# A change to a kernel

A Trainium2 kernel in Tile. Each change is traced through the code before it is run; then its result is given, and at the end why.

## The inputs

From the reference program:

~~~python
D_MODEL = 1024
BATCH = 1
SEQ = 512
DEPTH = 2
CTX_LEN = 256
GRID_W = 64
Q_BLOCK = 128
ROPE_BASE = 10000.0
HEAD_DIM = 64
N_BRANCH = 4
BRANCH_W = D_MODEL // N_BRANCH
MLA_HEADS = 4
MLA_Q_LORA = D_MODEL // 4
MLA_KV_LORA = D_MODEL // 8
MLA_NOPE = 64
MLA_ROPE = 32
MLA_V = 64
MLA_SCALE = (MLA_NOPE + MLA_ROPE) ** -0.5
RWKV_HEADS = 4
RWKV_N = 64
RWKV_DECAY_LORA = 64
RWKV_AAA_LORA = 64
RWKV_GN_EPS = 64e-5
RWKV_DECAY_SCALE = math.exp(-0.5)
RWKV_SPLITS = (BRANCH_W, BRANCH_W, BRANCH_W,
               RWKV_DECAY_LORA, RWKV_DECAY_LORA, RWKV_AAA_LORA, RWKV_AAA_LORA)
RWKV_SHIFT_W = sum(RWKV_SPLITS)
GQA_Q_HEADS = 4
GQA_KV_HEADS = 2
GQA_SCALE = HEAD_DIM ** -0.5
DIFF_HEADS = 4
DIFF_D = 32
DIFF_V = 64
DIFF_SCALE = DIFF_D ** -0.5
ALPHA = (2 * DEPTH) ** 0.25
BETA = (8 * DEPTH) ** -0.25
IN_W = sum(IN_SPLITS)
kernel_name = "hybrid_mla_rwkv7_gqa_diffattn_dit"
~~~

The reference program's inputs, by name, type and shape:

~~~text
x: float32 [1, 512, 1024]
c: float32 [1, 1024]
ctx: float32 [1, 256, 1024]
c_ctx: float32 [1024]
ada_w: float32 [2, 1024, 3072]
ada_b: float32 [2, 3072]
in_w: float32 [2, 1024, 7840]
mla_q_norm: float32 [2, 256]
mla_w_uq: float32 [2, 256, 384]
mla_kv_norm: float32 [2, 128]
mla_w_ukv: float32 [2, 128, 512]
rwkv_mu: float32 [2, 2, 1024]
rwkv_w0: float32 [2, 2, 256]
rwkv_w_up: float32 [2, 2, 64, 256]
rwkv_a0: float32 [2, 2, 256]
rwkv_a_up: float32 [2, 2, 64, 256]
rwkv_k_k: float32 [2, 256]
rwkv_k_a: float32 [2, 256]
rwkv_r_k: float32 [2, 256]
rwkv_gn_w: float32 [2, 256]
rwkv_gn_b: float32 [2, 256]
gqa_q_norm: float32 [2, 64]
gqa_k_norm: float32 [2, 64]
diff_lambda: float32 [2, 4, 32]
diff_subln: float32 [2, 64]
merge_b: float32 [2, 4096]
branch_w: float32 [2, 4, 256, 1024]
out_w: float32 [2, 1024, 1024]
ln_g: float32 [2, 1024]
ln_b: float32 [2, 1024]
~~~

## The kernel

This version passes the check below. Parts that the changes do not touch are left out, as marked.

~~~python
import math
from contextlib import ExitStack
import numpy as np
import concourse.bass as bass
import concourse.tile as tile
from concourse import mybir
from concourse._compat import with_exitstack
F32 = mybir.dt.float32
F32R = mybir.dt.float32r
I32 = mybir.dt.int32
BF16 = mybir.dt.bfloat16
AF = mybir.ActivationFunctionType
ALU = mybir.AluOpType
AX = mybir.AxisListType
DEPTH = 2
D = 1024
CTX = 256
LAT = 512
T = CTX + LAT
NT = T // 128
NCT = CTX // 128
GRID_W = 64
MLA_SCALE = 96 ** -0.5
GQA_SCALE = 64 ** -0.5
DIFF_SCALE = 32 ** -0.5
HALF_DECAY = 0.5 * math.exp(-0.5)
ALPHA = (2 * DEPTH) ** 0.25
GN_EPS = 64e-5
WCOLS = 1280
WBUFS = 5
NSLOT = (2, 2)
LEAD = (6, 1)
RATE = (1.0, 1.0)
FILL = ((0.8, 0.6, 1.0), (0.5, 0.4, 0.5))
QN = 256
GC = 2
def _cols():
# ... lines 38 to 46 left out
    b["wd"], b["ad"] = r(672 + 768, 128), r(672 + 896, 128)
    for i, o in enumerate((416, 1696, 2464, 3488)):
        b[f"og{i}"] = r(o, 256)
    for i in range(4):
# ... lines 51 to 53 left out
def _offsets():
    off, o = {}, 0
    for n, c in _cols().items():
        off[n] = (o, len(c))
        o += 8 * len(c) + (256 if n[:2] == "mg" else 0)
    return off, o
_PP = {}
# ... lines 61 to 65 left out
NPP = _o
_BC = {}
# ... lines 68 to 71 left out
NBC = _o
_BC_ATTN, _BC_RWKV = ("gqn", "gkn", "sub", "lam"), ("gnw", "gnb")
def _consts():
    c = {}
    row = np.repeat(np.arange(LAT // GRID_W), GRID_W).astype(np.float32)
    col = np.tile(np.arange(GRID_W), LAT // GRID_W).astype(np.float32)
# ... lines 78 to 101 left out
    c["sm0"] = np.tile(sm.reshape(1, 65 * GC), (128, 1))
# ... lines 103 to 109 left out
_ROPE = ("C64", "S64", "C32", "S32")
_ALWAYS = ("ident", "ones")
_MASKS = ("sm0", "sm1", "eye2", "gm0", "gm1") + tuple(f"lm{d}_{l}" for d in range(2) for l in range(6))
def _const_layout():
    lay, o = {}, 0
    c = _consts()
    groups = {"rope": _ROPE, "always": _ALWAYS, "masks": _MASKS,
              "rwkv": tuple(n for n in c if n not in _ROPE + _ALWAYS + _MASKS)}
    for g, names in groups.items():
        start = o
        for n in names:
            lay[n] = (g, o - start, c[n].shape[1])
            o += c[n].shape[1]
        groups[g] = (start, o - start, names)
    return lay, groups
def _prep(inp):
# ... lines 126 to 162 left out
    return {k: np.ascontiguousarray(v) for k, v in f.items()}
def run(gen):
    while True:
        try:
            next(gen)
        except StopIteration as e:
            return e.value
def beside(first, second, rate):
    due = 0.0
    for _ in first:
        due += rate
        while due >= 1:
            due -= 1
            next(second, None)
class _Kernel:
    def __init__(self, ctx, tc, a, out, tap):
# ... lines 179 to 181 left out
        pool = lambda name, bufs=1, **k: ctx.enter_context(tc.tile_pool(name=name, bufs=bufs, **k))
# ... lines 183 to 191 left out
    def t(self, pool, shape, tag, dt=F32, bufs=None):
        self.n += 1
        k = {} if bufs is None else {"bufs": bufs}
        return pool.tile(shape, dt, tag=tag, name=f"{tag}_{self.n}", **k)
    def tap(self, name, ap):
        if self.tap_fn is not None:
            self.tap_fn(self, name, ap)
    def psum(self, **tags):
        st = ExitStack()
        self.ps = {}
        for k, (banks, bufs) in tags.items():
            self.ps[k] = (banks, st.enter_context(
                self.tc.tile_pool(name=f"ps{k}{self.n}", bufs=bufs, space=bass.MemoryType.PSUM)))
        return st
    def with_bank(self, gen, tag):
        while True:
            keep, self.ps["A"] = self.ps["A"], self.ps[tag]
            try:
                next(gen)
            except StopIteration:
                return
            finally:
                self.ps["A"] = keep
            yield
    def P(self, tag):
        banks, pool = self.ps[tag]
        return self.t(pool, [128, banks, 512] if banks > 1 else [128, 512], "ps")
    def rsqrt(self, y, a, shape):
        v = self.nc.vector
        v.tensor_scalar(out=y.bitcast(I32), in0=a.bitcast(I32), scalar1=1, scalar2=None, op0=ALU.logical_shift_right)
        v.tensor_scalar(out=y.bitcast(I32), in0=y.bitcast(I32), scalar1=-1.0, scalar2=float(0x5F3759DF),
                        op0=ALU.mult, op1=ALU.add)
        u = self.t(self.sp, shape, "rsq", bufs=4)
        for _ in range(3):
            v.tensor_tensor(out=u, in0=y, in1=y, op=ALU.mult)
            v.scalar_tensor_tensor(out=u, in0=u, scalar=-0.5, in1=a, op0=ALU.mult, op1=ALU.mult)
            v.scalar_tensor_tensor(out=y, in0=u, scalar=1.5, in1=y, op0=ALU.add, op1=ALU.mult)
# ... lines 229 to 246 left out
    def mm3(self, outs, lh, ll, rh, rl, first, last):
        for p, (w, x) in enumerate(((lh, rh), (lh, rl), (ll, rh))):
            for o, s in outs:
                self.nc.tensor.matmul(o, lhsT=w, rhs=x[:, s] if s is not None else x,
                                      start=first and p == 0, stop=last and p == 2)
    def layer_norm_stats(self, st, eps):
        v = self.nc.vector
        mv = self.t(self.sp, [128, 2], "lnmv", bufs=4)
        v.bn_aggr(out=mv, in_=st)
        ve = self.t(self.sp, [128, 1], "lnve")
        v.tensor_scalar(out=ve, in0=mv[:, 1:2], scalar1=eps, scalar2=None, op0=ALU.add)
        rs = self.t(self.sp, [128, 1], "lnrs", bufs=4)
        self.rsqrt(rs, ve, [128, 1])
        return mv[:, 0:1], rs
# ... lines 261 to 274 left out
    def load_group(self, group, pool):
        lay, groups = _const_layout()
        o, n, names = groups[group]
        ct = self.t(pool, [128, n], "cst" + group, bufs=1)
        (self.nc.sync if group == "always" else self.nc.scalar).dma_start(out=ct, in_=self.a["cst"][:, o:o + n])
        for k in names:
            self.c[k] = ct[:, lay[k][1]:lay[k][1] + lay[k][2]]
    def load_masks(self, pool):
        lay, groups = _const_layout()
        o, n, names = groups["masks"]
        ct = self.t(pool, [128, n], "cstmasks", BF16, bufs=1)
        for i in range(0, n, 1024):
            raw = self.t(self.wp, [128, WCOLS], "wx", bufs=WBUFS)
            m = min(1024, n - i)
            self.nc.scalar.dma_start(out=raw[:, :m], in_=self.a["cst"][:, o + i:o + i + m])
            self.nc.scalar.activation(out=ct[:, i:i + m], in_=raw[:, :m], func=AF.Copy)
        for k in names:
            self.c[k] = ct[:, lay[k][1]:lay[k][1] + lay[k][2]]
    def layer_vectors(self, l):
        nc = self.nc
        pp = self.t(self.cp, [128, NPP], "pp", bufs=2)
        nc.sync.dma_start(out=pp, in_=self.a["pp"][l])
        return {k: pp[:, o:o + w] for k, (o, w) in _PP.items()}
    def load_rows(self, l, names, pool):
        a, b = _BC[names[0]][0], sum(_BC[names[-1]])
        bc = self.t(pool, [128, b - a], "bc", bufs=1)
        self.nc.scalar.dma_start(out=bc, in_=self.a["bc"][l][a:b].partition_broadcast(128))
        self.bc = {k: bc[:, _BC[k][0] - a:sum(_BC[k]) - a] for k in names}
    def new_ada(self):
        return self.t(self.cp, [128, 24, 2], "ada", bufs=2)
    def ada(self, l, ad, pp, pool, blocks, ahead=None):
        nc = self.nc
        for b in blocks:
            ps = self.P("A")
            for q in range(4):
                c = (b * 4 + q) * 1024
                if ahead is None:
                    yield from self.take_w()
                    w = self.t(self.wp, [128, WCOLS], "wx", bufs=WBUFS)
                else:
                    w = self.t(ahead[0], [128, 1024], "adaw", bufs=ahead[1])
                nc.sync.dma_start(out=w[:, :1024], in_=self.a["adaw"][l][:, c:c + 1024])
                for k in range(2):
                    nc.tensor.matmul(ps[:2], lhsT=self.cc[:, 2 * q + k], rhs=w[:, k * 512:k * 512 + 512],
                                     start=q == 0 and k == 0, stop=q == 3 and k == 1)
                self.wbusy = False
                yield
            row = self.t(pool, [128, 772], "rawsh", bufs=1)
            nc.scalar.activation(out=row[:2, :512], in_=ps[:2], func=AF.Copy)
            ps = self.P("A")
            for j in range(4):
                nc.tensor.transpose(ps[:, 2 * j:2 * j + 2], row[:2, j * 128:(j + 1) * 128], self.ident[:2, :2])
            yield
            for j in range(4):
                jj = 4 * b + j
                nc.vector.tensor_scalar(out=ad[:, jj], in0=ps[:, 2 * j:2 * j + 2], scalar1=pp["ada_b"][:, jj:jj + 1],
                                        scalar2=1.0 if jj < 16 and jj % 2 == 0 else 0.0, op0=ALU.add, op1=ALU.add)
    def gate_rows(self, ad, seg):
        nc = self.nc
        g = self.t(self.hp, [128, 1024], f"gate{seg}", bufs=1)
        for h in range(2):
            ps = self.P("A")
            for k in range(4):
                nc.tensor.matmul(ps[:, k * 128:k * 128 + 128], lhsT=ad[:, 16 + 4 * h + k, seg:seg + 1].to_broadcast([128, 128]),
                                 rhs=self.ident, start=True, stop=True)
            nc.scalar.activation(out=g[:, 512 * h:512 * h + 512], in_=ps, func=AF.Copy)
        return g
# ... lines 342 to 355 left out
    def normalise_all(self, xs, pool):
        nc, v = self.nc, self.nc.vector
        mv = self.t(pool, [128, NT, 2], "mv", bufs=1)
        for t, x in enumerate(xs):
            st = self.t(self.sp, [128, 2, 6], "lnst")
            for i in range(2):
# ... lines 362 to 366 left out
        v.scalar_tensor_tensor(out=nb, in0=mv[:, :, 0], scalar=-1.0, in1=r, op0=ALU.mult, op1=ALU.mult)
        for t, x in enumerate(xs):
            if t % 2:
                v.tensor_scalar(out=x, in0=x, scalar1=r[:, t:t + 1], scalar2=nb[:, t:t + 1], op0=ALU.mult, op1=ALU.add)
            else:
                nc.scalar.activation(out=x, in_=x, func=AF.Identity, scale=r[:, t:t + 1], bias=nb[:, t:t + 1])
    def make_xhat(self, d, xn, ad, mp):
        nc = self.nc
        m = self.t(mp, [128, T], "mt", bufs=3)
        for tt in self.parts(range(NT)):
            ps, w = self.tok_T(lambda t: xn[t][:, d * 128:(d + 1) * 128], 128, tt, "A")
# ... lines 378 to 393 left out
    def take_w(self):
        yield
        while self.wbusy:
            yield
        self.wbusy = True
    @staticmethod
    def cuts(mode):
        return {"even": [slice(0, 384), slice(384, T)], "seg": [slice(0, CTX), slice(CTX, T)], "lat": [slice(CTX, T)]}[mode]
# ... lines 402 to 418 left out
    def m_block(self, l, name, toks, use):
# ... lines 420 to 428 left out
        for i in range(0, len(toks), per):
            ps = self.P("A")
            tt = toks[i:i + per]
            for k, (hi, lo) in enumerate(pieces):
                for j, t in enumerate(tt):
                    s = slice(t * 128, t * 128 + 128)
                    for p, (x, w) in enumerate(((self.xh, hi), (self.xh, lo), (self.xl, hi))):
                        self.nc.tensor.matmul(ps[:, j * n:j * n + n], lhsT=x[k][:, s], rhs=w,
                                              start=k == 0 and p == 0 and j == 0,
                                              stop=k == 7 and p == 2 and j == len(tt) - 1)
                if k % 2 and k < 7:
                    yield
            for j, t in enumerate(tt):
                use(t, ps[:, j * n:j * n + n])
            if i + per < len(toks):
                yield
        self.wbusy = False
    def m_stream(self, l, name, toks, use):
# ... lines 447 to 457 left out
        for k0 in range(0, 8, kt):
            nk = min(kt, 8 - k0)
            hi, lo = self.w_split(self.a["inw"][l][:, off + k0 * n:off + (k0 + nk) * n], nk * n, eng=self.nc.vector)
            for k in range(k0, k0 + nk):
                c = slice((k - k0) * n, (k - k0) * n + n)
                for (ps, head, tail), t in zip(spots, toks):
                    s = slice(t * 128, t * 128 + 128)
                    for p, (x, w) in enumerate(((self.xh, hi), (self.xh, lo), (self.xl, hi))):
                        self.nc.tensor.matmul(ps, lhsT=x[k][:, s], rhs=w[:, c], start=k == 0 and p == 0 and head,
                                              stop=k == 7 and p == 2 and (tail or t == toks[-1]))
        for (ps, _, _), t in zip(spots, toks):
            use(t, ps)
    def scr(self, n):
        return self.t(self.ep, [128, T], "E")[:, :n]
    def rope(self, x, nh, n):
        v = self.nc.vector
        h = n // 2
        C = self.c[f"C{n}"].rearrange("p (t d) -> p t d", t=4)
        S = self.c[f"S{n}"].rearrange("p (t d) -> p t d", t=4)
        for a in range(0, 4, 2):
            xt = x[:, a:a + 2]
            bro = lambda ap: ap[:, a:a + 2].unsqueeze(2).to_broadcast([128, 2, nh, ap.shape[-1]])
            w = self.scr(2 * nh * n).rearrange("p (t h d) -> p t h d", t=2, h=nh)
            v.tensor_tensor(out=w[..., :h], in0=xt[..., h:], in1=bro(S[..., :h]), op=ALU.mult)
            v.tensor_tensor(out=w[..., h:], in0=xt[..., :h], in1=bro(S[..., h:]), op=ALU.mult)
            self.nc.gpsimd.tensor_tensor(out=xt, in0=xt, in1=bro(C), op=ALU.mult)
            v.tensor_tensor(out=xt, in0=xt, in1=w, op=ALU.add)
    def tok_T(self, src, n, toks, tag):
        ps = self.P(tag)
        for i, t in enumerate(toks):
            self.nc.tensor.transpose(ps[:n, i * 128:i * 128 + 128], src(t), self.ident)
        return ps[:n, :len(toks) * 128], slice(toks[0] * 128, (toks[-1] + 1) * 128)
    @staticmethod
    def parts(toks):
        return [p for p in ([t for t in toks if t < NCT], [t for t in toks if t >= NCT]) if p]
    def operand(self, src, n, toks, kind):
        nc = self.nc
        g = {"mla": 1, "gq": 2, "gk": 2, "dq": 3, "dk": 3}[kind]
        if g > 1:
            a, b = toks[0], toks[-1] + 1
            dup = self.t(self.ep, [128, T], "E").rearrange("p (t c) -> p t c", t=NT)
            nc.scalar.activation(out=dup[:, a:b, :g * n].rearrange("p t (g c) -> p t g c", g=g),
                                 in_=src(slice(a, b)).unsqueeze(2).to_broadcast([128, b - a, g, n]), func=AF.Copy)
            m = g * n
            src = lambda t: dup[:, t, :m]
        n *= g
        hi = self.t(self.qp, [128, T], "qk", F32R)
        lo = self.t(self.qp, [128, T], "qk", F32R) if kind in ("mla", "gq") else hi
        r = {"mla": slice(0, n), "gq": slice(0, n), "gk": slice(64, 128), "dq": slice(32, 64), "dk": slice(64, 96)}[kind]
        for tt in self.parts(toks):
            ps, s = self.tok_T(src, n, tt, "T")
            nc.scalar.activation(out=hi[:n, s], in_=ps, func=AF.Copy)
            nc.vector.tensor_tensor(out=lo[r, s], in0=ps[r], in1=hi[r, s].bitcast(F32), op=ALU.subtract)
            yield
        return (hi,) if lo is hi else (hi, lo)
    @staticmethod
    def halves(ap, like):
        return ap.rearrange("p (h c) -> p h c", h=2) if len(like.shape) == 3 else ap
    def scores(self, passes, t, den):
        nc = self.nc
        q = slice(t * 128, t * 128 + 128)
        ctx = t < NCT
        ps = self.P("S")
        sp = [(ps[:, 0, :CTX], slice(0, CTX))] if ctx else \
            [(ps[:, h, :384], slice(384 * h, 384 * h + 384)) for h in range(2)]
        for i, (qt, kt, n) in enumerate(passes):
            for o, s in sp:
                nc.tensor.matmul(o, lhsT=qt[:n, q], rhs=kt[:n, s], start=i == 0, stop=i == len(passes) - 1)
        v = ps[:, 0, :CTX] if ctx else ps[:, :, :384]
        nm = self.t(self.sp, [128, 1], "nmax", bufs=4)
        nc.vector.tensor_reduce(out=nm, in_=v, axis=AX.X if ctx else AX.XY, op=ALU.max, negate=True)
        e = self.t(self.ep, [128, T], "E")
        n = CTX if ctx else T
        nc.scalar.activation(out=self.halves(e[:, :n], v), in_=v, func=AF.Exp, bias=nm, accum_out=den)
        return e
    def values(self, es, den, tt, v2, O, col):
# ... lines 534 to 538 left out
        def turned(k0):
            pt = self.P("T")
            for k in range(g):
                for i, e in enumerate(es):
                    c = k * n + i * 128
                    nc.tensor.transpose(pt[:, c:c + 128], e[:, (k0 + k) * 128:(k0 + k) * 128 + 128], self.ident)
            hi = self.t(self.ep, [128, 512], "PH", F32R, bufs=2)
            lo = self.t(self.ep, [128, 512], "PL", F32R, bufs=2)
            nc.scalar.activation(out=hi, in_=pt, func=AF.Copy)
            nc.vector.tensor_tensor(out=lo, in0=pt, in1=hi.bitcast(F32), op=ALU.subtract)
            return hi, lo
# ... lines 550 to 572 left out
        yield
    def attention(self, qt, O, operands, score, v2):
        units = [range(t, t + QN // 128) for t in range(qt[0], NT, QN // 128)]
        ops, es, at = [], [], dict(scored=0, units=0, valued=0)
        def first():
            for h in range(4):
                while h > at["scored"] + 1:
                    yield
                ops.append((yield from operands(h)))
        def second():
            for h in range(4):
                while not ops:
                    yield
                op = ops.pop(0)
                for tt in units:
                    while at["units"] - at["valued"] >= 2:
                        yield
                    at["units"] += 1
                    den = self.t(self.sp, [128, len(tt)], "den", bufs=4)
                    e = []
                    for i, t in enumerate(tt):
                        e.append((yield from score(op, t, den[:, i:i + 1])))
                        yield
                    es.append((e, den, tt))
                at["scored"] += 1
        def third():
            for h in range(4):
                for _ in units:
                    while not es:
                        yield
                    yield from self.values(*es.pop(0), lambda k: v2(k, h), O, h * 64)
                    at["valued"] += 1
        gens = [third(), second(), first()]
        while gens:
            for g in list(gens):
                if next(g, 0) == 0:
                    gens.remove(g)
            yield
    def split_values(self, V2, t, src, nh, scale=None):
        nc = self.nc
        hi, lo = V2[:, t, :, :64], V2[:, t, :, 64:]
        if scale is None:
            nc.scalar.activation(out=hi, in_=src, func=AF.Copy)
            nc.vector.tensor_tensor(out=lo, in0=src, in1=hi.bitcast(F32), op=ALU.subtract)
        else:
            nc.scalar.activation(out=hi, in_=src, func=AF.Copy, scale=scale)
            nc.vector.scalar_tensor_tensor(out=lo, in0=src, scalar=scale, in1=hi.bitcast(F32),
                                           op0=ALU.mult, op1=ALU.subtract)
    def sum_sq(self, sqs, toks, mean, eps, scale, tag):
        nc = self.nc
        ps = self.P("A")
        for t in toks:
            for i, s in enumerate(sqs):
                nc.tensor.matmul(ps[:, t:t + 1], lhsT=s[:, t * 128:t * 128 + 128], rhs=self.c["ones"],
                                 start=i == 0, stop=i == len(sqs) - 1)
# ... lines 628 to 635 left out
    def latent(self, l, name, gain, lat, sq):
        nc = self.nc
        hi = self.t(self.qp, [128, T], "qk", F32R)
        lo = self.t(self.qp, [128, T], "qk", F32R)
        def use(ps, s):
            nc.scalar.activation(out=sq[:, s], in_=ps, func=AF.Square)
            nc.scalar.activation(out=hi[:, s], in_=ps, func=AF.Copy, scale=gain)
            nc.vector.scalar_tensor_tensor(out=lo[:, s], in0=ps, scalar=gain, in1=hi[:, s].bitcast(F32),
                                           op0=ALU.mult, op1=ALU.subtract)
        run(self.t_block(l, name, "lat" if lat else "even", use))
        return hi, lo
    def up_proj(self, w, n, hl, toks, use):
        nc = self.nc
        wh, wl = self.w_split(w, len(hl) * n)
        for t in toks:
            o = self.P("A")[:, :n]
            s = slice(t * 128, t * 128 + 128)
            for c, (h, lo) in enumerate(hl):
                ws = slice(c * n, c * n + n)
                for p, (x, ww) in enumerate(((h, wh), (h, wl), (lo, wh))):
                    nc.tensor.matmul(o, lhsT=x[:, s], rhs=ww[:, ws], start=c == 0 and p == 0,
                                     stop=c == len(hl) - 1 and p == 2)
            use(t, o)
    def mla_proj(self, l, qt, kr):
        nc = self.nc
        last = l == DEPTH - 1
        toks = range(NT)
        Qs = self.t(self.ap, [128, NT, 384], "Qs", bufs=1)
        Ks = self.t(self.ap, [128, NT, 384], "Ks", bufs=1).rearrange("p t (h c) -> p t h c", h=4)
        V2 = self.t(self.ap, [128, NT, 4, 128], "V2", F32R, bufs=1)
        sq = [self.scr(T) for _ in range(2)]
        ql = [self.latent(l, f"q{i}", self.pp["qn"][:, i:i + 1], last, sq[i]) for i in range(2)]
        rq = self.sum_sq(sq, qt, 256, 1e-6, MLA_SCALE, "rq")
        self.up_proj(self.a["wuq"][l], 384, ql, qt,
                     lambda t, o: nc.scalar.activation(out=Qs[:, t], in_=o, func=AF.Copy, scale=rq[:, t:t + 1]))
        sq = self.scr(T)
        kl = self.latent(l, "kv", self.pp["kvn"], False, sq)
        rk = self.sum_sq([sq], toks, 128, 1e-6, 1.0, "rkv")
        def use(t, o):
            o = o.rearrange("p (h c) -> p h c", h=4)
            nc.scalar.activation(out=Ks[:, t, :, :64], in_=o[..., :64], func=AF.Copy, scale=rk[:, t:t + 1])
            self.split_values(V2, t, o[..., 64:], 4, rk[:, t:t + 1])
        self.up_proj(self.a["wukv"][l], 512, [kl], toks, use)
        self.rope(Qs.rearrange("p t (h c) -> p t h c", h=4)[:, NCT:, :, 64:], 4, 32)
        self.rope(kr[:, NCT:].unsqueeze(2), 1, 32)
        nc.vector.tensor_copy(Ks[:, :, :, 64:], kr.unsqueeze(2).to_broadcast([128, NT, 4, 32]))
        return Qs, Ks, V2
    def mla_attn(self, qt, O, Qs, Ks, V2):
        def operands(h):
            q, ql = yield from self.operand(lambda t: Qs[:, t, h * 96:(h + 1) * 96], 96, qt, "mla")
            k, kl = yield from self.operand(lambda t: Ks[:, t, h], 96, range(NT), "mla")
            return [(q, k, 96), (q, kl, 96), (ql, k, 96)]
        return self.attention(qt, O, operands, self.score, lambda k, h: V2[:, k, h])
    def score(self, op, t, den):
        return self.scores(op, t, den)
        yield
    def head_rms(self, x, nh, toks, scale, eps):
        nc = self.nc
        k = len(toks)
        a, b = toks[0], toks[-1] + 1
        m = self.t(self.sp, [128, k * nh], "hm")
        for i in range(0, k, k // 2):
            n = k // 2 * nh
            sq = self.scr(n * 64)
            nc.scalar.activation(out=sq.rearrange("p (t c) -> p t c", t=k // 2), in_=x[:, a + i:a + i + k // 2], func=AF.Square)
            nc.vector.tensor_reduce(out=m[:, i * nh:i * nh + n], in_=sq.rearrange("p (h d) -> p h d", d=64), axis=AX.X, op=ALU.add)
        nc.vector.tensor_scalar(out=m, in0=m, scalar1=1.0 / 64, scalar2=eps, op0=ALU.mult, op1=ALU.add)
        r = self.t(self.sp, [128, k * nh], "hr", bufs=3)
        self.rsqrt(r, m, [128, k * nh])
        if scale != 1.0:
            nc.vector.tensor_scalar(out=r, in0=r, scalar1=scale, scalar2=None, op0=ALU.mult)
        return r
    def scale_heads(self, x, nh, toks, r, g, eng):
        a, b = toks[0], toks[-1] + 1
        shape = [128, b - a, nh, 64]
        xv = x[:, a:b].rearrange("p t (h d) -> p t h d", h=nh)
        r = r.rearrange("p (t h) -> p t h", h=nh).unsqueeze(3).to_broadcast(shape)
        self.nc.vector.tensor_tensor(out=xv, in0=xv, in1=r, op=ALU.mult)
        eng.tensor_tensor(out=xv, in0=xv, in1=self.bc[g].unsqueeze(1).unsqueeze(1).to_broadcast(shape), op=ALU.mult)
    def gkv_proj(self, l):
        nc = self.nc
        toks = range(NT)
        Ks = self.t(self.ap, [128, NT, 384], "Ks", bufs=1)[:, :, :128]
        V2 = self.t(self.ap, [128, NT, 4, 128], "V2", F32R, bufs=1)[:, :, :2]
        kr = self.t(self.ap, [128, NT, 32], "kr", bufs=1)
        def use(t, o):
            nc.vector.tensor_copy(kr[:, t], o[:, 256:])
            nc.scalar.activation(out=Ks[:, t], in_=o[:, :128], func=AF.Copy)
            self.split_values(V2, t, o[:, 128:256].rearrange("p (h d) -> p h d", h=2), 2)
        self.m_stream(l, "gkv", toks, use)
        r = self.head_rms(Ks, 2, toks, 1.0, 1e-6)
        self.scale_heads(Ks, 2, toks, r, "gkn", nc.vector)
        self.rope(Ks[:, NCT:].rearrange("p t (h d) -> p t h d", h=2), 2, 64)
        return Ks, V2, kr
    def gq_proj(self, l, qt):
        nc = self.nc
        Qs = self.t(self.ap, [128, NT, 384], "Qs", bufs=1)[:, :, :256]
        self.m_stream(l, "gq", qt, lambda t, o: nc.scalar.activation(out=Qs[:, t], in_=o, func=AF.Copy))
        r = self.head_rms(Qs, 4, qt, GQA_SCALE, 1e-6)
        self.scale_heads(Qs, 4, qt, r, "gqn", nc.vector)
        self.rope(Qs[:, NCT:].rearrange("p t (h d) -> p t h d", h=4), 4, 64)
        return Qs
    def gqa_attn(self, qt, O, Qs, Ks, V2):
        keys = {}
        def operands(h):
            kv = h // 2
            if h % 2 == 0:
                (keys[kv],) = yield from self.operand(lambda t: Ks[:, t, kv * 64:(kv + 1) * 64], 64, range(NT), "gk")
            q, ql = yield from self.operand(lambda t: Qs[:, t, h * 64:(h + 1) * 64], 64, qt, "gq")
            return [(q, keys[kv], 128), (ql, keys[kv], 128)]
        return self.attention(qt, O, operands, self.score, lambda k, h: V2[:, k, h // 2])
    def diff_proj(self, l, qt):
        nc = self.nc
        toks = range(NT)
        Qs = self.t(self.ap, [128, NT, 384], "Qs", bufs=1)[:, :, :256]
        Ks = self.t(self.ap, [128, NT, 384], "Ks", bufs=1)[:, :, :256]
        V2 = self.t(self.ap, [128, NT, 4, 128], "V2", F32R, bufs=1)
        self.m_stream(l, "dk", toks, lambda t, o: nc.scalar.activation(out=Ks[:, t], in_=o, func=AF.Copy))
        self.m_stream(l, "dq", qt, lambda t, o: nc.scalar.activation(out=Qs[:, t], in_=o, func=AF.Copy, scale=DIFF_SCALE))
        self.m_stream(l, "dv", toks, lambda t, o: self.split_values(V2, t, o.rearrange("p (h d) -> p h d", h=4), 4))
        for x in (Ks, Qs):
            self.rope(x[:, NCT:].rearrange("p t (h d) -> p t h d", h=8), 8, 32)
        return Qs, Ks, V2
    def diff_attn(self, l, qt, O, Qs, Ks, V2):
        nc = self.nc
        toks = range(NT)
        lam_init = 0.8 - 0.6 * math.exp(-0.3 * l)
        lm = self.bc["lam"].rearrange("p (a b d) -> p a b d", a=2, b=2)
        pr = self.t(self.sp, [128, 2, 32], "lmp")
        nc.vector.tensor_tensor(out=pr, in0=lm[:, :, 0], in1=lm[:, :, 1], op=ALU.mult)
        ls = self.t(self.sp, [128, 2], "lms")
        nc.vector.tensor_reduce(out=ls, in_=pr, axis=AX.X, op=ALU.add)
        nc.scalar.activation(out=ls, in_=ls, func=AF.Exp)
        nlam = self.t(self.sp, [128, 1], "nlam")
        nc.vector.tensor_tensor(out=nlam, in0=ls[:, 1:2], in1=ls[:, 0:1], op=ALU.subtract)
        nc.vector.tensor_scalar(out=nlam, in0=nlam, scalar1=-lam_init, scalar2=None, op0=ALU.add)
        def operands(h):
            ops = []
            for s in (2 * h, 2 * h + 1):
                (k,) = yield from self.operand(lambda t: Ks[:, t, s * 32:(s + 1) * 32], 32, toks, "dk")
                (q,) = yield from self.operand(lambda t: Qs[:, t, s * 32:(s + 1) * 32], 32, qt, "dq")
                ops.append([(q, k, 96)])
            return ops
        def score(ops, t, den):
            n = CTX if t < NCT else T
            e1 = self.scores(ops[0], t, den)
            yield
            d2 = self.t(self.sp, [128, 1], "den2", bufs=4)
            e2 = self.scores(ops[1], t, d2)
            nc.vector.reciprocal(d2, d2)
            nc.vector.scalar_tensor_tensor(out=d2, in0=d2, scalar=den, in1=nlam, op0=ALU.mult, op1=ALU.mult)
            nc.vector.scalar_tensor_tensor(out=e1[:, :n], in0=e2[:, :n], scalar=d2, in1=e1[:, :n],
                                           op0=ALU.mult, op1=ALU.add)
            return e1
        yield from self.attention(qt, O, operands, score, lambda k, h: V2[:, k, h])
        r = self.head_rms(O, 4, qt, 1.0 - lam_init, 1e-5)
        self.scale_heads(O, 4, qt, r, "sub", nc.gpsimd)
    @staticmethod
    def po(t):
        return 1 + 128 * t if t < NCT else 3 + 128 * t
    def shifted(self, l, name, idx, tag):
        nc = self.nc
        raw = self.t(self.fp, [128, 772], "rawsh", bufs=1)
        for a, b in ((0, 1), (257, 259), (771, 772)):
            nc.gpsimd.memset(raw[:, a:b], 0.0)
        def use(ps, s):
            a = 1 if s.start == 0 else 259
            nc.scalar.activation(out=raw[:, a:a + s.stop - s.start], in_=ps, func=AF.Copy)
        yield from self.t_block(l, name, "seg", use)
        o = self.t(self.ip, [128, 772], tag)
        nc.vector.tensor_scalar(out=o, in0=raw, scalar1=self.mu0[:, idx:idx + 1], scalar2=None, op0=ALU.mult)
        mid = o[:, 1:771]
        nc.vector.scalar_tensor_tensor(out=mid, in0=raw[:, 0:770], scalar=self.pp["mup"][:, idx:idx + 1], in1=mid,
                                       op0=ALU.mult, op1=ALU.add)
        nc.vector.scalar_tensor_tensor(out=mid, in0=raw[:, 2:772], scalar=self.pp["mun"][:, idx:idx + 1], in1=mid,
                                       op0=ALU.mult, op1=ALU.add)
        return o
    def rwkv_inputs(self, l):
        v, pp = self.nc.vector, self.pp
        small = lambda n, w: self.t(self.ip, [128, w], n)
        self.mu0 = small("mu0", 8)
        v.tensor_tensor(out=self.mu0, in0=pp["mup"], in1=pp["mun"], op=ALU.add)
        v.tensor_scalar(out=self.mu0, in0=self.mu0, scalar1=-1.0, scalar2=1.0, op0=ALU.mult, op1=ALU.add)
        self.hw0, self.ha0, self.c1, self.c2 = small("hw0", 4), small("ha0", 4), small("c1", 2), small("c2", 2)
        v.tensor_scalar(out=self.hw0, in0=pp["w0"], scalar1=0.5, scalar2=None, op0=ALU.mult)
        v.tensor_scalar(out=self.ha0, in0=pp["a0"], scalar1=0.5, scalar2=None, op0=ALU.mult)
        v.tensor_scalar(out=self.c2, in0=pp["ka"], scalar1=0.5, scalar2=None, op0=ALU.mult)
        v.tensor_scalar(out=self.c1, in0=self.c2, scalar1=-1.0, scalar2=1.0, op0=ALU.mult, op1=ALU.add)
# ... lines 824 to 842 left out
    def key_norm(self, k, hp):
        nc, v = self.nc, self.nc.vector
        sq = self.t(self.fp, [128, 772], "rawsh", bufs=1)
        nc.scalar.activation(out=sq, in_=k, func=AF.Square, scale=self.nkk[:, hp:hp + 1])
        ps = self.P("A")
        for t in range(NT):
            nc.tensor.matmul(ps[:, 2 * t:2 * t + 2], lhsT=sq[:, self.po(t):self.po(t) + 128], rhs=self.bones,
                             start=True, stop=True)
        ss = self.t(self.sp, [128, 2 * NT], "kss")
        v.tensor_scalar(out=ss, in0=ps[:, :2 * NT], scalar1=1e-12, scalar2=None, op0=ALU.add)
        self.rsqrt(self.krs[:, 2 * NT * hp:2 * NT * (hp + 1)], ss, [128, 2 * NT])
    def rwkv_setup(self):
        self.lora = {}
        for n in ("wup", "aup"):
            w = self.t(self.rp, [128, 2, 128], n, bufs=1)
            self.nc.gpsimd.memset(w, 0.0)
            self.lora[n] = w
        self.krz = []
        for i in range(self.nslot):
            z = self.t(self.rp, [128, GC, 2, 2, 64], f"krz{i}", bufs=1)
            self.nc.gpsimd.memset(z, 0.0)
            self.krz.append(z)
        self.nkrz = 0
    def rwkv(self, l, O, new, need_ctx):
# ... lines 867 to 875 left out
        for hp in range(2):
# ... lines 877 to 893 left out
            YT = self.t(self.rp, [128, T], "YT", bufs=1)
# ... lines 895 to 900 left out
            S = {}
            for d in range(2):
                S[d] = self.t(self.rp, [128, 64], f"S{d}", bufs=2)
                gp.memset(S[d], 0.0)
            todo = [(d, g) for gg in zip(*order) for d, g in enumerate(gg)]
            prep, ready, scan = [], {0: [], 1: []}, {0: None, 1: None}
            def prepare(d, g):
                st = {}
                yield from self.rwkv_prepare(env, d, g, st)
                ready[d].append((g, st))
            def step(x):
                try:
                    next(x)
                    return True
                except StopIteration:
                    return False
            held = 0
            while todo or held:
# ... lines 919 to 921 left out
                for d in range(2):
                    if scan[d] is None and ready[d]:
                        g, st = ready[d].pop(0)
                        scan[d] = self.rwkv_chunks(env, d, g, st, S)
                    if scan[d] is not None and not step(scan[d]):
# ... lines 927 to 930 left out
            if hp == 0:
                Y = O[1] = new()
# ... lines 933 to 939 left out
            for tt in self.parts(toks):
                a, b, n, w = tt[0], tt[-1] + 1, 2 * len(tt), 128 * len(tt)
                psy, psk = self.P("B"), self.P("B")
                for i, t in enumerate(tt):
                    nc.tensor.transpose(psy[:, i * 128:i * 128 + 128], YT[:, t * 128:t * 128 + 128], self.ident)
                for i, t in enumerate(tt):
                    nc.tensor.transpose(psk[:, i * 128:i * 128 + 128], ks[:, self.po(t):self.po(t) + 128], self.ident)
                g3 = lambda ap: ap.rearrange("p (h d) -> p h d", d=64)
# ... lines 948 to 967 left out
    def rwkv_prepare(self, env, d, g, st):
        nc, v, sc, gp = self.nc, self.nc.vector, self.nc.scalar, self.nc.gpsimd
        c, hp = self.c, env["hp"]
        W = 64 * GC
# ... lines 972 to 977 left out
        H = [slice(0, 64), slice(64, 128)]
# ... lines 979 to 996 left out
        P = self.t(self.rp, [128, GC, 65], "P", bufs=self.nslot)
# ... lines 998 to 1001 left out
        KR = self.krz[self.nkrz % self.nslot]
# ... lines 1003 to 1006 left out
        BK = self.t(self.rp, [128, GC, 3, 64], "BK", bufs=2)
# ... lines 1008 to 1022 left out
        G = []
# ... lines 1024 to 1033 left out
        Z = self.t(self.rp, [128, GC, 64], "Z", bufs=self.nslot)
# ... lines 1035 to 1041 left out
        BT = self.t(self.rp, [128, 2, GC, 64], "BT", bufs=self.nslot)
        SV = self.t(self.rp, [128, GC, 2, 64], "SV", bufs=self.nslot)
        AV = self.t(self.rp, [128, GC, 64], "AV", bufs=self.nslot)
        for lev in range(1, 6):
            X = tmp(64)
# ... lines 1047 to 1051 left out
            M = tmp(64)
            v.tensor_tensor(out=M, in0=p3(ps), in1=b4(f"lm{d}_{lev}"), op=ALU.mult)
            yield
            if lev in (1, 2):
# ... lines 1056 to 1060 left out
                sc.activation(out=f4(BT[:, h]), in_=ps[:, :W], func=AF.Copy)
            elif lev == 3:
                ps = self.P("B")
                for i in range(GC):
# ... lines 1065 to 1067 left out
                for h in range(2):
                    sc.activation(out=SV[H[1 - h], :, h], in_=p3(ps)[H[1 - h]], func=AF.Copy)
            elif lev == 4:
                ps = self.P("B")
                for i in range(GC):
# ... lines 1073 to 1083 left out
    def rwkv_chunks(self, env, d, g, st, S):
        nc, v, sc = self.nc, self.nc.vector, self.nc.scalar
        H = [slice(0, 64), slice(64, 128)]
        KR, G, BT, SV, AV, Z, P, end = (st[k] for k in ("KR", "G", "BT", "SV", "AV", "Z", "P", "end"))
        W = 64 * GC
# ... lines 1089 to 1122 left out
    def gate(self, th, g):
        self.nc.scalar.activation(out=th, in_=g, func=AF.Tanh, scale=0.5)
        self.nc.vector.scalar_tensor_tensor(out=th, in0=th, scalar=1.0, in1=g, op0=ALU.add, op1=ALU.mult)
    def out_gate(self, l, i, O, toks, pool):
        def use(t, g):
            th = self.t(pool, [128, 256], "oth", bufs=1)
            self.gate(th, g)
            self.nc.gpsimd.tensor_tensor(out=O[:, t], in0=O[:, t], in1=th, op=ALU.mult)
        yield from self.m_block(l, f"og{i}", toks, use)
    def merge_tanh(self, out, pg, i, j):
        self.nc.scalar.activation(out=out, in_=pg, func=AF.Tanh, scale=0.5, bias=self.hmb[:, i * 8 + j:i * 8 + j + 1])
    def early_gates(self, l, i, toks, new, pool):
        base, n = toks[0] * 128, len(toks) * 128
        G = new()
        yield from self.m_block(l, f"og{i}", toks, lambda t, g: self.gate(G[:, t], g))
        th = new().rearrange("p t c -> p (t c)")
        ths = [th[:, j * n:(j + 1) * n] for j in range(NT * 256 // n)]
        ths += [self.t(pool, [128, n], f"eg{j}", bufs=1) for j in range(len(ths), 8)]
        for j in range(8):
            def use(pg, s, bh, bl):
                self.merge_tanh(ths[j][:, s.start - base:s.stop - base], pg, i, j)
            yield from self.t_block(l, f"mg{i}_{j}", "even" if len(toks) == NT else "lat", use)
        return G, ths
    def merge(self, l, i, O, toks, y, first, early=None):
        nc = self.nc
        base, n = toks[0] * 128, len(toks) * 128
        mode = "even" if len(toks) == NT else "lat"
        cut = lambda s: slice(s.start - base, s.stop - base)
        oh, ol = [], []
        for c in range(2):
            h = self.t(self.mp, [128, n], "oT", F32R, bufs=4)
            lo = self.t(self.mp, [128, n], "oT", F32R, bufs=4)
            for tt in self.parts(toks):
                ps, s = self.tok_T(lambda t: O[:, t, c * 128:(c + 1) * 128], 128, tt, "A")
                s = cut(s)
                nc.scalar.activation(out=h[:, s], in_=ps, func=AF.Copy)
                nc.vector.tensor_tensor(out=lo[:, s], in0=ps, in1=h[:, s].bitcast(F32), op=ALU.subtract)
            oh.append(h)
            ol.append(lo)
        def project(j, s, bh, bl, tanh):
            s = cut(s)
            pb = self.P("A")[:, :s.stop - s.start]
            for c in range(2):
                w = slice(c * 128, c * 128 + 128)
                self.mm3([(pb, s)], bh[:, w], bl[:, w], oh[c], ol[c], c == 0, c == 1)
            th = tanh(s)
            if first:
                nc.vector.scalar_tensor_tensor(out=y[j][:, s], in0=th, scalar=1.0, in1=pb, op0=ALU.add, op1=ALU.mult)
            else:
                nc.vector.scalar_tensor_tensor(out=th, in0=th, scalar=1.0, in1=pb, op0=ALU.add, op1=ALU.mult)
                eng = nc.gpsimd if early is None or j % 2 else nc.vector
                eng.tensor_tensor(out=y[j][:, s], in0=y[j][:, s], in1=th, op=ALU.add)
        if early is not None:
            for j in range(8):
                if j % 4 == 0:
                    o, w = _offsets()[0][f"mg{i}_{j}"]
                    src = self.a["inw"][l][:, o:o + 4 * (8 * w + 256)].rearrange("p (j c) -> p j c", j=4)[:, :, 8 * w:]
                    wh, wl = self.w_split(src, 1024)
                w = slice(j % 4 * 256, j % 4 * 256 + 256)
                for s in self.cuts(mode):
                    project(j, s, wh[:, w], wl[:, w], lambda s: early[j][:, s])
                yield
            return
        for j in range(8):
            def use(pg, s, bh, bl):
                def tanh(_):
                    th = self.t(self.mp, [128, 384 if mode == "even" else 512], "mth", bufs=2)[:, :s.stop - s.start]
                    self.merge_tanh(th, pg, i, j)
                    return th
                project(j, s, bh, bl, tanh)
            yield from self.t_block(l, f"mg{i}_{j}", mode, use)
    def out_operands(self, y, n):
        nc = self.nc
        yh, yl = [], []
        for j in range(8):
            a = self.t(self.xp, [128, T], "xh", F32R)[:, :n]
            b = self.t(self.xp, [128, T], "xh", F32R)[:, :n]
            nc.scalar.activation(out=a, in_=y[j], func=AF.Copy, scale=0.25)
            nc.vector.scalar_tensor_tensor(out=b, in0=y[j], scalar=0.25, in1=a.bitcast(F32),
                                           op0=ALU.mult, op1=ALU.subtract)
            yh.append(a)
            yl.append(b)
        return yh, yl
    def out_weights(self, l, hf, pool):
        ws = []
        for k0 in range(0, 8, 2):
            o = (hf * 8 + k0) * 512
            wh, wl = self.w_split(self.a["outw"][l][:, o:o + 1024], 1024, (pool, f"ow{hf}", 4))
            ws += [(wh[:, i:i + 512], wl[:, i:i + 512]) for i in (0, 512)]
        return ws
# ... lines 1213 to 1233 left out
def _run_layers(K, only=None):
    nc, tc = K.nc, K.tc
    vec = K.load_consts()
    mk = lambda name, bufs=1: tc.tile_pool(name=name, bufs=bufs)
    ad = K.new_ada()
    with mk("xn0") as xp0, K.psum(A=(1, 8)):
        xn = []
        for t in range(NT):
            x = K.t(xp0, [128, 1024], "xn", bufs=NT)
            nc.sync.dma_start(out=x, in_=K.a["xin"][t * 128:(t + 1) * 128])
            xn.append(x)
        K.normalise_all(xn, xp0)
        K.xh, K.xl = [], []
        for b in range(4):
            run(K.ada(0, ad, vec, xp0, [b], (xp0, 12)))
            for d in (2 * b, 2 * b + 1):
                K.make_xhat(d, xn, ad, xp0)
    for l in range(DEPTH):
        last = l == DEPTH - 1
        qt = range(NCT, NT) if last else range(NT)
        K.pp = vec
        O = {}
        newO = lambda: K.t(K.op, [128, NT, 256], "O")
        nxt = {}
        right = ExitStack()
        mkr = lambda name: right.enter_context(tc.tile_pool(name=name, bufs=1, side="right"))
        K.ip = mkr(f"ri{l}")
        def fill():
            yield from K.rwkv_inputs(l)
            if l == 0:
                yield from K.ada(0, ad, vec, K.fp, range(4, 6))
            if not last:
                nxt["vec"] = K.layer_vectors(l + 1)
                nxt["ad"] = K.new_ada()
                yield from K.ada(l + 1, nxt["ad"], nxt["vec"], K.fp, range(4))
            for i in (2, 0):
                while i not in ready:
                    yield
                yield from K.out_gate(l, i, O[i], qt, K.fp)
        ready = set()
        with mk(f"qk{l}", 8) as K.qp, mk(f"ep{l}", 5) as K.ep, mk(f"at{l}") as K.ap, mk(f"fl{l}") as K.fp, \
                K.psum(S=(2, 2), T=(1, 2), F=(1, 1), O=(1, 1)):
            K.ps["A"] = K.ps["T"]
            K.load_group("rope", K.ap)
            K.load_rows(l, _BC_ATTN, K.ap)
            filler = K.with_bank(fill(), "F")
            def free():
                while K.wbusy:
                    next(filler, None)
            Kg, Vg, kr = K.gkv_proj(l)
            Qg = K.gq_proj(l, qt)
            O[2] = newO()
            beside(K.gqa_attn(qt, O[2], Qg, Kg, Vg), filler, FILL[l][0])
            free()
            ready.add(2)
            m = K.mla_proj(l, qt, kr)
            O[0] = newO()
            beside(K.mla_attn(qt, O[0], *m), filler, FILL[l][1])
            free()
            ready.add(0)
            dd = K.diff_proj(l, qt)
            O[3] = newO()
            beside(K.diff_attn(l, qt, O[3], *dd), filler, FILL[l][2])
            run(filler)
        for i in (0, 2, 3):
            K.tap(f"o{i}_{l}", O[i])
        if only == "attn":
            return
        left = ExitStack()
        yp = left.enter_context(mk(f"y{l}"))
        y = [K.t(yp, [128, len(qt) * 128], f"y{j}") for j in range(8)]
        K.rp = mkr(f"rw{l}")
        K.nslot = NSLOT[l]
        with mk(f"mg{l}") as K.mp, K.psum(A=(1, 4), B=(1, 3), Y=(1, 1)):
            early = [None, None]
            def merges():
                for i in (0, 2, 3):
                    yield from K.merge(l, i, O[i], qt, y, i == 0)
                    if i == 0:
                        yield from K.out_gate(l, 3, O[3], qt, K.mp)
                if last:
                    while 1 not in O:
                        yield
                    early[:] = yield from K.early_gates(l, 1, qt, newO, K.mp)
                    half = lambda ap: ap[:, NCT:, :128]
                    nc.gpsimd.tensor_tensor(out=half(O[1]), in0=half(O[1]), in1=half(early[0]), op=ALU.mult)
            def scan():
                gen = K.rwkv(l, O, newO, not last)
                while True:
                    with tc.high_priority():
                        if next(gen, 0) == 0:
                            return
                    yield
            rest = merges()
            beside(scan(), rest, RATE[l])
            run(rest)
            K.tap(f"o1_{l}", O[1])
            right.close()
            if only == "mix":
                left.close()
                return
            K.hp = mkr(f"h{l}")
            h = {}
            for t in qt:
                h[t] = K.t(K.hp, [128, 1024], f"h{t}")
                nc.gpsimd.dma_start(out=h[t], in_=K.a["xin"][t * 128:(t + 1) * 128] if l == 0 else
                                    K.xs[t * 128:(t + 1) * 128])
            g = K.t(K.hp, [128, 1024], "lng")
            nc.scalar.dma_start(out=g, in_=K.a["lng"][l].partition_broadcast(128))
            b = K.t(K.hp, [128, 1024], "lnb")
            nc.scalar.dma_start(out=b, in_=K.a["lnb"][l].partition_broadcast(128))
            gates = {s: K.gate_rows(ad, s) for s in ((1,) if last else (0, 1))}
            if last:
# ... lines 1347 to 1349 left out
            else:
                run(K.out_gate(l, 1, O[1], qt, K.mp))
            run(K.merge(l, 1, O[1], qt, y, False, early[1]))
        with K.psum(A=(1, 8)):
            ys = K.out_operands(y, len(qt) * 128)
# ... lines 1355 to 1358 left out
            def first(t, st):
                K.normalise(h[t], 1e-5, st, g, b)
                nc.sync.dma_start(out=K.out[(t - NCT) * 128:(t - NCT + 1) * 128] if last else
                                  K.xs[t * 128:(t + 1) * 128], in_=h[t])
            def second(t):
                if not last:
                    K.normalise(h[t], 1e-6)
# ... lines 1366 to 1382 left out
def tile_kernel(ctx, tc, a, out, tap=None, only=None):
    K = _Kernel(ctx, tc, a, out, tap)
    _run_layers(K, only)
def kernel(**inputs):
    import concourse.bacc as _bacc
    import concourse.tile as _tile
    from concourse.bass_utils import run_bass_kernel_spmd as _run
    arrays = _prep(inputs)
    nc = _bacc.Bacc("TRN2", target_bir_lowering=False, num_devices=1)
    a = {k: nc.dram_tensor(f"in_{k}_dram", v.shape, F32, kind="ExternalInput").ap() for k, v in arrays.items()}
    out = nc.dram_tensor("out_0_dram", (LAT, D), F32, kind="ExternalOutput").ap()
    with _tile.TileContext(nc) as tc:
        tile_kernel(tc, a, out)
    r = _run(nc, [{f"in_{k}_dram": v for k, v in arrays.items()}], core_ids=[0])
    return r.results[0]["out_0_dram"].reshape(1, LAT, D)
~~~

## The check

Each version is built for the chip and then run in the instruction-level simulator with its race detector on. The run must end, and the outputs must be finite and agree with the reference within bounds. A version can fail by a data race, a semaphore race, a deadlock, NaN or inf, wrong values, a read of memory that it has not written, or a refusal by the build. The simulator fills memory that was never written with NaN and refuses most reads of bytes that still belong to an earlier tile. Tile gives a tile its slot at its first write; tiles of one tag take their slots in the order in which the code first writes them, while other ready work may be reordered; a deadlock over slots is found when the kernel is built.

## Change 1, to the kernel above

~~~diff
--- before.py
+++ after.py
@@ -680,12 +680,12 @@
         self.rope(kr[:, NCT:].unsqueeze(2), 1, 32)
         nc.vector.tensor_copy(Ks[:, :, :, 64:], kr.unsqueeze(2).to_broadcast([128, NT, 4, 32]))
         return Qs, Ks, V2
-    def mla_attn(self, qt, O, Qs, Ks, V2):
+    def mla_attn(self, qt, Qs, Ks, V2):
         def operands(h):
             q, ql = yield from self.operand(lambda t: Qs[:, t, h * 96:(h + 1) * 96], 96, qt, "mla")
             k, kl = yield from self.operand(lambda t: Ks[:, t, h], 96, range(NT), "mla")
             return [(q, k, 96), (q, kl, 96), (ql, k, 96)]
-        return self.attention(qt, O, operands, self.score, lambda k, h: V2[:, k, h])
+        return self.attention(qt, self.aO, operands, self.score, lambda k, h: V2[:, k, h])
     def score(self, op, t, den):
         return self.scores(op, t, den)
         yield
@@ -735,7 +735,7 @@
         self.scale_heads(Qs, 4, qt, r, "gqn", nc.vector)
         self.rope(Qs[:, NCT:].rearrange("p t (h d) -> p t h d", h=4), 4, 64)
         return Qs
-    def gqa_attn(self, qt, O, Qs, Ks, V2):
+    def gqa_attn(self, qt, Qs, Ks, V2):
         keys = {}
         def operands(h):
             kv = h // 2
@@ -743,7 +743,7 @@
                 (keys[kv],) = yield from self.operand(lambda t: Ks[:, t, kv * 64:(kv + 1) * 64], 64, range(NT), "gk")
             q, ql = yield from self.operand(lambda t: Qs[:, t, h * 64:(h + 1) * 64], 64, qt, "gq")
             return [(q, keys[kv], 128), (ql, keys[kv], 128)]
-        return self.attention(qt, O, operands, self.score, lambda k, h: V2[:, k, h // 2])
+        return self.attention(qt, self.aO, operands, self.score, lambda k, h: V2[:, k, h // 2])
     def diff_proj(self, l, qt):
         nc = self.nc
         toks = range(NT)
@@ -756,7 +756,7 @@
         for x in (Ks, Qs):
             self.rope(x[:, NCT:].rearrange("p t (h d) -> p t h d", h=8), 8, 32)
         return Qs, Ks, V2
-    def diff_attn(self, l, qt, O, Qs, Ks, V2):
+    def diff_attn(self, l, qt, Qs, Ks, V2):
         nc = self.nc
         toks = range(NT)
         lam_init = 0.8 - 0.6 * math.exp(-0.3 * l)
@@ -787,7 +787,8 @@
             nc.vector.scalar_tensor_tensor(out=e1[:, :n], in0=e2[:, :n], scalar=d2, in1=e1[:, :n],
                                            op0=ALU.mult, op1=ALU.add)
             return e1
-        yield from self.attention(qt, O, operands, score, lambda k, h: V2[:, k, h])
+        yield from self.attention(qt, self.aO, operands, score, lambda k, h: V2[:, k, h])
+        O = self.aO
         r = self.head_rms(O, 4, qt, 1.0 - lam_init, 1e-5)
         self.scale_heads(O, 4, qt, r, "sub", nc.gpsimd)
     @staticmethod
@@ -1266,7 +1267,7 @@
                 nxt["vec"] = K.layer_vectors(l + 1)
                 nxt["ad"] = K.new_ada()
                 yield from K.ada(l + 1, nxt["ad"], nxt["vec"], K.fp, range(4))
-            for i in (2, 0):
+            for i in (3, 2, 0):
                 while i not in ready:
                     yield
                 yield from K.out_gate(l, i, O[i], qt, K.fp)
@@ -1280,20 +1281,19 @@
             def free():
                 while K.wbusy:
                     next(filler, None)
-            Kg, Vg, kr = K.gkv_proj(l)
-            Qg = K.gq_proj(l, qt)
-            O[2] = newO()
-            beside(K.gqa_attn(qt, O[2], Qg, Kg, Vg), filler, FILL[l][0])
-            free()
-            ready.add(2)
-            m = K.mla_proj(l, qt, kr)
-            O[0] = newO()
-            beside(K.mla_attn(qt, O[0], *m), filler, FILL[l][1])
-            free()
-            ready.add(0)
-            dd = K.diff_proj(l, qt)
-            O[3] = newO()
-            beside(K.diff_attn(l, qt, O[3], *dd), filler, FILL[l][2])
+            for n, i in enumerate((3, 2, 0)):
+                if i == 3:
+                    m = K.diff_proj(l, qt)
+                    gen = K.diff_attn(l, qt, *m)
+                elif i == 2:
+                    Kg, Vg, kr = K.gkv_proj(l)
+                    gen = K.gqa_attn(qt, K.gq_proj(l, qt), Kg, Vg)
+                else:
+                    gen = K.mla_attn(qt, *K.mla_proj(l, qt, kr))
+                O[i] = K.aO = newO()
+                beside(gen, filler, FILL[l][n])
+                free()
+                ready.add(i)
             run(filler)
         for i in (0, 2, 3):
             K.tap(f"o{i}_{l}", O[i])
@@ -1307,10 +1307,8 @@
         with mk(f"mg{l}") as K.mp, K.psum(A=(1, 4), B=(1, 3), Y=(1, 1)):
             early = [None, None]
             def merges():
-                for i in (0, 2, 3):
-                    yield from K.merge(l, i, O[i], qt, y, i == 0)
-                    if i == 0:
-                        yield from K.out_gate(l, 3, O[3], qt, K.mp)
+                for i in (3, 2, 0):
+                    yield from K.merge(l, i, O[i], qt, y, i == 3)
                 if last:
                     while 1 not in O:
                         yield
~~~

### Trace

1. The diff, hunk by hunk.
 - `mla_attn`: parameter `O` is gone; `self.aO` goes into `self.attention(...)`.
 - `gqa_attn`: the same.
 - `diff_attn`: `self.aO` goes into `yield from self.attention(...)`, then `O = self.aO` feeds `head_rms` and `scale_heads`.
 - `fill()`: the gate loop is `(3, 2, 0)`; gate 3 now uses `K.fp` and bank F in place of `K.mp`.
 - Attention phase: one loop over `(3, 2, 0)`, with `O[i] = K.aO = newO()` after `gen` is built. Tags Qs, Ks, V2, kr, O, E, qk.
 - `merges()`: order 3, 2, 0; `first` is `i == 3`; the `out_gate` call for 3 is removed.

2. Does the new order break the projections' names? `kr` is produced by `Kg, Vg, kr = K.gkv_proj(l)` at n = 1 and used at n = 2 in `K.mla_proj(l, qt, kr)`, so it exists before its first read. `self.bc` is loaded by `K.load_rows(l, _BC_ATTN, K.ap)` before the loop, so `diff_attn` finds "lam" and "sub". The Qs, Ks and V2 tags each have one buffer and the same full shape before slicing. Phase n's readers are issued before phase n+1's first write of those tags, because `beside` exhausts `first`. The reordering closes here.

3. Which FILL rate goes with which phase? `FILL[l][n]` is indexed by position, so diff gets 0.8 and MLA gets 1.0 in layer 0. That only changes how often the filler is stepped; `run(filler)` finishes it anyway.

4. `K.wbusy`: `free()` runs after every attention and steps the filler until the weight flag is down. At n = 0 `diff_proj` runs before the filler has been stepped, as `gkv_proj` did. After diff, `free()` precedes `gkv_proj`. The added `free()` after MLA precedes `run(filler)` and is harmless. Can the filler spin in `free()` at `while i not in ready: yield`? Nothing printed suggests it holds the flag there: `ada` lowers it after its matmuls and `m_block` ends with `self.wbusy = False`. The line that raises it in `m_block` is left out.

5. When is `self.aO` read? Each method must be classed as a generator or a plain function.
 - `diff_attn` has `yield from self.attention(...)` in its own body, so it is a generator. `gen = K.diff_attn(l, qt, *m)` runs none of it. Its body starts inside `beside`, after `O[3] = K.aO = newO()`, so `self.aO` is O[3] there. The tail `O = self.aO` also runs inside that `beside`, before the loop rebinds the name. Diff is correct.
 - `gqa_attn` has `yield from` only inside the nested `operands`. Its own body is `keys = {}`, a def and `return self.attention(qt, self.aO, ...)`. It is a plain function and runs at the call.
 - `mla_attn` is likewise a plain function that ends in `return`.
 `attention` is itself a generator, but its arguments are evaluated when it is called.

6. The loop by hand, layer 0.
 - n = 0, i = 3: `gen` is unstarted. Tile X3 = `newO()`; O[3] = aO = X3. Diff attention passes X3 to `values`; then X3 is scaled by `head_rms` and `scale_heads`. `ready` = {3}.
 - n = 1, i = 2: `gen = K.gqa_attn(qt, K.gq_proj(l, qt), Kg, Vg)` runs now, and `self.aO` is still X3. Only then is X2 made, with O[2] = aO = X2. GQA runs with its output argument X3. `ready` = {3, 2}.
 - n = 2, i = 0: `K.mla_attn(qt, *...)` captures X2. Then X0 is made, O[0] = aO = X0. MLA runs with X2. `ready` = {3, 2, 0}.
 No AttributeError arises at n = 1, since `aO` was set at n = 0. In layer 1 the same shift recurs.

7. Does anything else write X0 or X2 in time? The output argument of `attention` reaches memory only through `self.values(*es.pop(0), lambda k: v2(k, h), O, h * 64)`. The store in `values` is left out, but the tile handed over is the shifted one. X0 is the argument of no attention. Apart from the attention phase, the printed lines that write an O[0] are those of `out_gate`: `self.nc.gpsimd.tensor_tensor(out=O[:, t], in0=O[:, t], in1=th, op=ALU.mult)`. That instruction reads X0 through `in0` over 256 columns for each t of `qt`, and its own write is the first write of X0. So the bytes are read with no producer.

8. Is that read reached on every schedule? `fill()` ends with i = 0 and `yield from K.out_gate(l, 0, O[0], qt, K.fp)`, and `run(filler)` forces it to the end in layer 0. Within that call `m_block` reaches `use(t, ...)` for tokens 0 to 5. Nothing orders a writer before it, because there is none. The X2 gate may also come early: after `ready.add(2)` the filler may gate X2 while MLA has stored only part of it, or nothing. That depends on how far the filler has advanced, so it is possible; the X0 read is certain.

9. What do those bytes hold? X0 gets its slot at its first write, the gate instruction itself. The `op` pool's buffer count is in the part of `__init__` left out. If the slot was never used, the simulator holds NaN there. If it held an earlier tile, the read meets bytes that this tile has not written. Either way it is a read of X0 before any write. NaN in an output would be a later consequence: `merge(l, 0, ...)` transposes `O[:, t, ...]` and carries it into `y`.

10. Remaining consequences. X3 first holds diff, then is overwritten by GQA without the "sub" scaling, so the branch behind O[3] would be wrong, and O[2] would hold MLA. The `out_gate(3)` filler may interleave with GQA's stores into X3; Tile tracks RAW, WAR and WAW through its access history and sets the semaphores, so that is an ordering on wrong data and not a race. These are value errors that come behind the missing write.

11. The merge hunk: `K.merge(..., i == 3)` is the first trip and writes `y[j]` through the `first` branch; 2 and 0 then add in. The removed `out_gate(l, 3, ...)` is replaced by the filler's, which is done before this phase. `y` is written before it is accumulated. This place closes.

12. Weighing. The certain fault is the argument captured before the new tile exists: in layer 0 GQA goes into O[3]'s tile, MLA into O[2]'s, and O[0] is never written before its gate reads it. The first failure expected is that read of unwritten memory, possibly already at O[2] if its gate comes early. NaN in a result ranks next, should the read itself be let through, and wrong values after that. The forecast is a failure by a read of memory with no writer.

Verdict before the run: it reads memory that it has not written, or goes out of bounds (chance of passing: 2 in 100).

### Result

The version read memory that it had not written, or went out of bounds.

~~~text
RuntimeError: Attempt to read data for sbuf tensor O_606_3122 (id: 424) accessed memory that's partially uninitialized
~~~

## Trying a fix

Steps 5 to 7 found this fault. `O_606_3122` is a tile of tag "O" read before its bytes were all written. The repair must bind `K.aO` before `gqa_attn` and `mla_attn` evaluate `self.aO`; the loop top serves all three branches.

~~~diff
--- before.py
+++ after.py
@@ -1283,4 +1283,5 @@
                     next(filler, None)
             for n, i in enumerate((3, 2, 0)):
+                O[i] = K.aO = newO()
                 if i == 3:
                     m = K.diff_proj(l, qt)
@@ -1291,5 +1292,4 @@
                 else:
                     gen = K.mla_attn(qt, *K.mla_proj(l, qt, kr))
-                O[i] = K.aO = newO()
                 beside(gen, filler, FILL[l][n])
                 free()
~~~

Each attention now receives the tile of its own branch, and `ready.add(i)` follows its stores, so every gate reads written data. Diff still finds O[3] in `self.aO` until its tail ends. The number and order of O tiles stay the same, and slots are given at first write, so the earlier `newO()` adds no space. The remaining risk is a fault of the new branch order, such as a slot deadlock through left-out lines; it looks small. Chance of passing: 90 in 100.

The patched version passed the check.

The pass confirms that a tile bound at the loop top reaches the attention of its own branch; the patched version was not run on a chip. It cures the fault and gives up no part of the change. "The repair must bind `K.aO` before" is too strong: passing the tile as an argument would also serve. No deadlock over slots appeared. The printed code shows no other place to mend.

## Why change 1 failed

The rule is Python's: a call evaluates its arguments when it is made, and a function without `yield` in its own body runs at that call, while a generator's body waits for its first `next`. It is read from the code. Before the change, `O[2] = newO()` and `O[0] = newO()` stood ahead of the calls that took those tiles as arguments. A chip would be harmed too (not run): by the code, MLA never reaches O[0], and GQA overwrites the diff result.

The trace in hindsight. The forecast was right. Steps 5 and 6 decided it by separating the generator from the two plain functions and following `aO` through X3, X2 and X0. Recounted: three tiles and two shifted captures in layer 0, gate tokens 0 to 5, FILL 0.8 for diff and 1.0 for MLA. The result settles that the read is refused before any wrong value or NaN is reported. Its word "partially" also settles step 8's doubt: X2, partly stored by MLA, is read first, since X0 has no writer before its gate. Step 7 rests on the store in `values` and step 9 on the `op` pool's buffer count, both left out; step 4 rests on `m_block`'s left-out lines and on `t_block`, which is left out too. Step 10's second fault, GQA and MLA stored in the wrong branches, has the same cause and is gone in the patched version, whose pass also fits the closings of steps 2, 4 and 11.

To carry over. When an output tile moves from an argument to an attribute that is rebound per phase, check for each callee whether it is a generator or a plain function that returns one. The plain function reads the attribute at the call, before a rebinding that follows it. The generator reads it when its body gets to that line, so the attribute must still hold the right tile then.
